# A change to a kernel

A Trainium2 kernel in Tile for eight cores. Each change is traced through the code before it is run; then its result is given, and at the end why.

## The inputs

From the reference program:

~~~python
D_MODEL = 1024
BATCH = 1
SEQ = 256
DEPTH = 2
CTX_LEN = 256
GRID_W = 64
ROPE_BASE = 10000.0
EPS = 1e-6
Q_BLOCK = 128
MLA_HEADS = 8
MLA_Q_RANK = 256
MLA_KV_RANK = 128
MLA_NOPE = 64
MLA_ROPE = 32
MLA_V = 64
MLA_QK = MLA_NOPE + MLA_ROPE
CONV_CH = 512
CONV_W = 31
GQA_HEADS = 8
GQA_KV_HEADS = 2
GQA_HD = 64
N_BRANCH = 3
IN_SIZES = (MLA_Q_RANK, MLA_KV_RANK, MLA_ROPE, 2 * CONV_CH, GQA_HEADS * GQA_HD, GQA_KV_HEADS * GQA_HD, GQA_KV_HEADS * GQA_HD, N_BRANCH * D_MODEL)
D_IN = MLA_Q_RANK + MLA_KV_RANK + MLA_ROPE + 2 * CONV_CH + GQA_HEADS * GQA_HD + 2 * GQA_KV_HEADS * GQA_HD + N_BRANCH * D_MODEL
N_EXPERTS = 16
N_GROUPS = 4
EXPERTS_PER_GROUP = N_EXPERTS // N_GROUPS
TOP_K = 2
D_EXPERT = 512
kernel_name = "hybrid_mla_conformer_gqa_moe_dit"
_drawn_inputs = setup_float32
def setup_float32(seed: int = 0) -> dict:
    key = jax.random.key(0)
    ks = jax.random.split(key, 32)
    cnt = [0]
    def nrm(shape, scale):
        k = ks[cnt[0]]
        cnt[0] += 1
        return scale * jax.random.normal(k, shape, jnp.float32)
    def gain(shape):
        return 1.0 + nrm(shape, 0.02)
    L, D, E, F = DEPTH, D_MODEL, N_EXPERTS, D_EXPERT
    return {
        'x': nrm((BATCH, SEQ, D), 1.0),
        'c': nrm((BATCH, D), 1.0),
        'ctx': nrm((BATCH, CTX_LEN, D), 1.0),
        'c_ctx': nrm((D,), 1.0),
        'w_mod': nrm((L, D, 6 * D), 0.5 * D ** -0.5),
        'b_mod': nrm((L, 6 * D), 0.02),
        'norm1_g': gain((L, D)),
        'norm2_g': gain((L, D)),
        'w_in': nrm((L, D, D_IN), D ** -0.5),
        'mla_q_norm': gain((L, MLA_Q_RANK)),
        'mla_kv_norm': gain((L, MLA_KV_RANK)),
        'mla_w_uq': nrm((L, MLA_Q_RANK, MLA_HEADS * MLA_QK), MLA_Q_RANK ** -0.5),
        'mla_w_ukv': nrm((L, MLA_KV_RANK, MLA_HEADS * (MLA_NOPE + MLA_V)), MLA_KV_RANK ** -0.5),
        'mla_q_gain': gain((L, MLA_QK)),
        'mla_k_gain': gain((L, MLA_QK)),
        'mla_w_o': nrm((L, MLA_HEADS * MLA_V, D), (MLA_HEADS * MLA_V) ** -0.5),
        'conv_w': nrm((L, CONV_W, CONV_CH), CONV_W ** -0.5),
        'conv_b': nrm((L, CONV_CH), 0.02),
        'conv_ln_g': gain((L, CONV_CH)),
        'conv_ln_b': nrm((L, CONV_CH), 0.02),
        'conv_w_o': nrm((L, CONV_CH, D), CONV_CH ** -0.5),
        'gqa_q_gain': gain((L, GQA_HD)),
        'gqa_k_gain': gain((L, GQA_HD)),
        'gqa_w_o': nrm((L, GQA_HEADS * GQA_HD, D), (GQA_HEADS * GQA_HD) ** -0.5),
        'w_out': nrm((L, D, D), D ** -0.5),
        'router_w': nrm((D, E), D ** -0.5),
        'router_bias': nrm((E,), 0.01),
        'moe_w_gate': nrm((L, E, D, F), D ** -0.5),
        'moe_w_up': nrm((L, E, D, F), D ** -0.5),
        'moe_w_down': nrm((L, E, F, D), F ** -0.5),
    }
def setup_float32(seed=0):
    import zlib
    import numpy as np
    out = dict(_drawn_inputs(seed))
    spreads = {}
    factors = {'norm1_g': 8.0,
     'mla_q_norm': 8.0,
     'mla_kv_norm': 4.573,
     'mla_q_gain': 8.0,
     'mla_k_gain': 8.0,
     'conv_b': 10.697,
     'conv_ln_g': 3.034,
     'conv_ln_b': 4.478,
     'gqa_q_gain': 8.0,
     'gqa_k_gain': 8.0}
    for name, (base, spread) in spreads.items():
        noise = np.random.default_rng([zlib.crc32(name.encode()), seed]).standard_normal(out[name].shape)
        drawn = base * np.exp(spread * noise) if base else spread * noise
        out[name] = __import__('jax').numpy.asarray(drawn.astype(out[name].dtype))
    for name, factor in factors.items():
        out[name] = (out[name] * factor).astype(out[name].dtype)
    return out
def setup_inputs():
    return {k: jnp.asarray(v).astype(jnp.bfloat16) for k, v in setup_float32(0).items()}
~~~

## The kernel

This version passes the check below. Parts that the changes do not touch are left out, as marked.

~~~python
import numpy as np
import concourse.bass as bass
from concourse import mybir
CORES = ("core_a", "core_b", "hbm")
BF = mybir.dt.bfloat16
HF = mybir.dt.float16
F32 = mybir.dt.float32
ACT = mybir.ActivationFunctionType
ALU = mybir.AluOpType
AX = mybir.AxisListType
EPS = 1e-6
GROUPS = [list(range(8))]
LNEXP = "natural_log_exp_and_others"
EXPTANH = "exp_and_others"
def input_shard_spec():
    return {
        "w_mod": (None, None, CORES),
        "b_mod": (None, CORES),
        "mla_w_uq": (None, None, CORES),
        "mla_w_ukv": (None, None, CORES),
        "mla_w_o": (None, None, CORES),
        "gqa_w_o": (None, None, CORES),
# ... lines 23 to 31 left out
def _rope_tables():
    tok = np.arange(256)
    row, col = tok // 64, tok % 64
# ... lines 35 to 54 left out
    for r in range(8):
# ... lines 56 to 58 left out
        own2[r, :, 0:64] = np.tile(c64[:, cols], (2, 1))
        own2[r, :, 64:128] = np.tile(s64[:, cols], (2, 1))
# ... lines 61 to 94 left out
def kernel(tc, ins, outs):
# ... lines 96 to 107 left out
    with es:
# ... lines 109 to 114 left out
        def mm_tile(shape, name, dt=F32):
            return psm.tile(shape, dt, name=name, tag="mm")
        def st_tile(shape, name, dt=F32):
            return pss.tile(shape, dt, name=name, tag="st")
        wq = []
        DEPTH = 3
        NDVE = 25
        hold = []
        def wload(out, in_):
            i = nc.sync.dma_start(out=out, in_=in_)
            if hold:
                tc.add_manual_dep(i.ins, hold.pop().ins.name,
                                  mybir.DependencyInfo(mybir.DependencyClass.Sync, mybir.DependencyReason.DATA),
                                  reason="exchange first")
            if len(wq) >= DEPTH:
                tc.add_manual_dep(i.ins, wq[-DEPTH].ins.name,
                                  mybir.DependencyInfo(mybir.DependencyClass.Sync, mybir.DependencyReason.DATA),
                                  reason="throttle")
            wq.append(i)
            return i
        def ag(out, in_, pattern, stream=None):
            with tc.collective(replica_groups=GROUPS, shared_outs=[out], sems=1, stream=stream) as cc:
                (recv,) = cc.sems
                inc = cc.remote_dma_broadcast_einops(out, in_, remote_sem=recv, repeat=pattern)
                cc.wait_inc(recv, inc, acquire=[out])
        def a2a(out, in_, pattern, stream=None):
            with tc.collective(replica_groups=GROUPS, shared_outs=[out], sems=1, stream=stream) as cc:
                (recv,) = cc.sems
                inc = cc.remote_dma_broadcast_einops(out, in_, remote_sem=recv, rearrange=pattern)
                cc.wait_inc(recv, inc, acquire=[out])
        nc.scalar.preload_act_table_set(LNEXP)
        rows_c = cst.tile([16, 128], BF, name="rows_c")
        nc.sync.dma_start(out=rows_c[0:8], in_=ins["c"][0].rearrange("(k p) -> k p", p=128))
        nc.sync.dma_start(out=rows_c[8:16], in_=ins["c_ctx"][:].rearrange("(k p) -> k p", p=128))
        cmat = cst.tile([128, c_all.shape[1]], F32, name="cmat")
        nc.sync.dma_start(out=cmat[:, 0:128], in_=d_all[:, 0:128])
        rows_a = cst.tile([128, 128], BF, name="rows_a")
# ... lines 152 to 158 left out
        ident_t = cst.tile([128, 128], BF, name="ident_t")
# ... lines 160 to 172 left out
        def load_mod(l):
            w = wts.tile([128, 8, 768], BF, name="wmod", tag="big")
            for j in range(4):
                wload(w[:, 2 * j:2 * j + 2], ins["w_mod"][l].rearrange("(k p) f -> p k f", p=128)[:, 2 * j:2 * j + 2])
            return w
        wmod = load_mod(0)
        xown = tmp.tile([64, 1024], BF, name="xown", tag="f2k", bufs=5)
# ... lines 180 to 182 left out
        for j in range(4):
            t = tmp.tile([128, 1024], BF, name=f"xrow{j}", tag="f2k", bufs=5)
            nc.sync.dma_start(out=t[:], in_=ins[("x", "ctx")[j // 2]][0, (j % 2) * 128:(j % 2) * 128 + 128])
            xrows.append(t)
        rows_b = cst.tile([128, 128], BF, name="rows_b")
# ... lines 188 to 193 left out
        gm = cst.tile([4, 128], BF, name="gm")
        gg = cst.tile([4, 128], BF, name="gg")
# ... lines 196 to 199 left out
        tmla = cst.tile([128, 512], F32, name="tmla")
        tgqa = cst.tile([128, 512], F32, name="tgqa")
        town = cst.tile([64, 64], F32, name="town")
        core = cst.tile([128, 320], F32, name="core")
        cosk, sink, foldq, selv = core[:, 0:64], core[:, 64:128], core[:, 128:256], core[:, 256:320]
        iota_h = cst.tile([128, 128], HF, name="iota_h")
        ones_h = cst.tile([64, 128], HF, name="ones_h")
        nc.vector.memset(ones_h[:], 1.0)
        tri_h = cst.tile([64, 128], HF, name="tri_h")
        lnsel = cst.tile([16, 128], F32, name="lnsel")
        rw = cst.tile([128, 8, 16], BF, name="rw")
        rbias_b = cst.tile([64, 16], BF, name="rbias_b")
        def load_attn(l):
            w = {}
            wi = ins["w_in"][l].rearrange("(k p) f -> p k f", p=128)
            w["cin"] = wts.tile([128, 8, 128], BF, name="wcin")
            w["lat"] = wts.tile([128, 8, 832], BF, name="wlat")
            w["gq"] = wts.tile([128, 8, 128], BF, name="wgq")
            w["gate"] = wts.tile([128, 8, 384], BF, name="wgate")
            w["uq"] = wts.tile([128, 2, 128], BF, name="wuq")
            w["ukv"] = wts.tile([128, 128], BF, name="wukv")
            w["wo2"] = wts.tile([128, 8, 128], BF, name="wo2")
            w["wco"] = wts.tile([128, 8, 128], BF, name="wco")
# ... lines 223 to 238 left out
        def partner(t, o, n, d, a=2, pin=False):
            for half in range(2):
                i = nc.vector.tensor_copy(
                    t[:, :, d:d + n].rearrange("p k (a h j) -> p k a h j", a=a, h=2)[:, :, :, half],
                    t[:, :, o:o + n].rearrange("p k (a h j) -> p k a h j", a=a, h=2)[:, :, :, 1 - half])
                if pin:
                    tc.keep_in_program_order(i)
        def load_attn2(l, w):
            wi = ins["w_in"][l].rearrange("(k p) f -> p k f", p=128)
            for j in range(3):
                wload(w["gate"][:, :, j * 128:(j + 1) * 128], wi[:, :, bass.ds(pid * 128 + 2208 + 1024 * j, 128)])
            wload(w["wo2"][0:64], ins["mla_w_o"][l].rearrange("(r p) f -> p r f", p=64))
            wload(w["wo2"][64:128], ins["gqa_w_o"][l].rearrange("(r p) f -> p r f", p=64))
            wload(w["wco"][0:64], ins["conv_w_o"][l].rearrange("(r p) f -> p r f", p=64))
            if l == 0:
                wload(w["wco"][64:128], ins["conv_w_o"][l].rearrange("(r p) f -> p r f", p=64))
        def load_out(l):
            w = wts.tile([128, 8, 1024], BF, name="wout", tag="big")
            for j in range(4):
                wload(w[:, 2 * j:2 * j + 2],
                      ins["w_out"][l].rearrange("(k p) f -> p k f", p=128)[:, 2 * j:2 * j + 2])
            return w
        def load_down(l):
            w = wts.tile([128, 8, 1024], BF, name="wd", tag="big")
            for e in range(2):
                for j in range(2):
                    wload(w[:, 4 * e + 2 * j:4 * e + 2 * j + 2],
                          ins["moe_w_down"][l, e].rearrange("(k p) f -> p k f", p=128)[:, 2 * j:2 * j + 2])
            return w
        def load_moe(l):
            w = {}
            for e in range(2):
                for nm, key in (("g", "moe_w_gate"), ("u", "moe_w_up")):
                    t = wts.tile([128, 8, 512], BF, name=f"w{nm}{e}")
                    for j in range(4):
                        wload(t[:, 2 * j:2 * j + 2], ins[key][l, e].rearrange("(k p) f -> p k f", p=128)[:, 2 * j:2 * j + 2])
                    w[nm, e] = t
            return w
        identh = cst.tile([128, 128], HF, name="identh")
        nc.vector.tensor_copy(identh[:], ident)
        epsb = cst.tile([128, 1], F32, name="epsb")
# ... lines 280 to 285 left out
        vc = cst.tile([128, 16], F32, name="vc")
        nc.vector.tensor_copy(vc[:], vc_ps[:])
        sil = cst.tile([128, 16], F32, name="sil")
# ... lines 289 to 293 left out
        s_bf = cst.tile([128, 8, 4], BF, name="s_bf")
# ... lines 295 to 299 left out
        va = cst.tile([128, 128], F32, name="va")
        nc.vector.tensor_copy(va[:], va_ps[:])
        def mod_params(l, wmod):
# ... lines 303 to 307 left out
            mine = act.tile([128, 6, 2], F32, name=f"mod_mine{l}")
# ... lines 309 to 312 left out
            allm = act.tile([128, 8, 12], F32, name=f"mod_all{l}")
# ... lines 314 to 316 left out
        def mod_finish(l, allm):
            m = allm[:].rearrange("p r f -> p (r f)").rearrange("p (j k s) -> p j k s", j=6, k=8)
            A1 = act.tile([128, 8, 2], F32, name=f"A1_{l}")
            A2 = act.tile([128, 8, 2], F32, name=f"A2_{l}")
            G1 = act.tile([128, 8, 2], F32, name=f"G1_{l}")
            for A, j, off in ((A1, 1, 28), (A2, 4, 44)):
                nc.vector.scalar_tensor_tensor(
                    out=A[:], in0=m[:, j], scalar=1.0,
                    in1=va[:, off + 8 * l:off + 8 + 8 * l].unsqueeze(2).broadcast_to([128, 8, 2]),
                    op0=ALU.add, op1=ALU.mult)
            nc.vector.tensor_scalar(G1[:], m[:, 2], 0.5, None, op0=ALU.mult)
            return dict(A1=A1[:], B1=m[:, 0], G1=G1[:], A2=A2[:], B2=m[:, 3], G2=m[:, 5])
        ssq = cst.tile([128, 5], F32, name="ssq")
        def row_norm(src, P, j, eng):
            junk = tmp.tile([128, 1024], BF, name="junk", tag="mwp", bufs=1)
            nc.scalar.activation(junk[0:P], src[0:P], ACT.Square, accum_out=ssq[0:P, j:j + 1])
            nc.scalar.activation(ssq[0:P, j:j + 1], ssq[0:P, j:j + 1], ACT.Ln, scale=1.0 / 1024, bias=epsb[0:P, 0:1])
            nc.scalar.activation(ssq[0:P, j:j + 1], ssq[0:P, j:j + 1], ACT.Exp, scale=-0.5)
            if P == 64:
                xn = act.tile([128, 1024], F32, name="xno", tag="call")
            else:
                xn = tmp.tile([128, 1024], F32, name="xn", tag="PT", bufs=2)
            eng.tensor_scalar(xn[0:P], src[0:P], ssq[0:P, j:j + 1], None, op0=ALU.mult)
            return xn
        xnT = act.tile([128, 8, 512], F32, name="xnT", tag="oall")
        def row_tile(j, xn):
            for h in range(2):
                op_ = mm_tile([128, 4, 128], "xnps")
                for k in range(4):
                    nc.tensor.transpose(op_[:, k], xn[:, (4 * h + k) * 128:(4 * h + k + 1) * 128], identf)
                if h == 0:
                    nc.scalar.copy(xnT[:, 0:4, j * 128:(j + 1) * 128], op_[:])
                else:
                    nc.vector.tensor_copy(xnT[:, 4:8, j * 128:(j + 1) * 128], op_[:])
        def rstd_from(ps, shape, name):
            r = tmp.tile(shape, F32, name=name, tag=name)
            nc.scalar.activation(r[:], ps, ACT.Ln, bias=epsb[0:shape[0], 0:1])
            nc.scalar.activation(r[:], r[:], ACT.Exp, scale=-0.5)
            return r
        def split(src, hi, lo):
            nc.scalar.copy(hi, src)
            return nc.vector.tensor_tensor(out=lo, in0=src, in1=hi, op=ALU.subtract)
        def norm_mod(A, B, ntok, parts, pre=None, table=False):
            ns = ntok // 32
            xv = xT[:, :, 0:ntok]
            t1 = tmp.tile([128, 8, ntok], F32, name="nt1", tag="f2k", bufs=5)
            if pre is None:
                sq = tmp.tile([128, 8, ntok], F32, name="nsq", tag="f2k", bufs=5)
# ... lines 365 to 368 left out
                xa = tmp.tile([128, 8, ntok], F32, name="xa", tag="f2k", bufs=5)
                nc.vector.tensor_tensor(out=xa[:].rearrange("p k (s t) -> p k s t", s=ns), in0=xv.rearrange("p k (s t) -> p k s t", s=ns),
                                        in1=A[:, :, 0:ns].unsqueeze(3).broadcast_to([128, 8, ns, 32]), op=ALU.mult)
                sqs = tmp.tile([128, ntok], F32, name="sqs", bufs=1)
# ... lines 373 to 382 left out
            h = tmp.tile([128, parts, 8, ntok], HF, name="hT", tag="hT", bufs=1)
# ... lines 384 to 389 left out
        xT = cst.tile([128, 8, 64], F32, name="xT")
# ... lines 391 to 395 left out
        xoT = act.tile([128, 8, 64], F32, name="xoT", tag="KG")
        op_ = mm_tile([128, 8, 64], "xops")
        for k in range(8):
            nc.tensor.transpose(op_[:, k], xn[0:64, k * 128:(k + 1) * 128], identf[0:64, 0:64])
# ... lines 400 to 408 left out
        def vectors():
            vb_ps = st_tile([128, 128], "vb_ps", BF)
            nc.tensor.transpose(vb_ps[:], rows_b[:], ident)
            vb = cst.tile([128, 128], F32, name="vb")
# ... lines 413 to 428 left out
            gv_ = cst.tile([128, 5, 4], F32, name="gvec")
# ... lines 430 to 441 left out
        for l in range(2):
            last = l == 1
            NQ = 256 if last else 512
            nsq = 1 if last else 2
            NP = 1 if last else 2
            WF = HF if last else F32
            idw = identh[:] if last else identf
            if last:
                _, hT = norm_mod(mods["A1"], mods["B1"], 64, 1, table=True)
                hall = act.tile([128, 8, NP, 8, 64], HF, name="hall", tag="hall")
                ag(hall[:].rearrange("p r c k n -> p r (c k n)"), hT[:].rearrange("p c k n -> p (c k n)"), "R p f -> S p R f")
                def hk(c, k, ns=2):
                    return hall[:, :, c, k].rearrange("p r (s t) -> p s r t", s=2)[:, 0:ns]
            else:
                hT = hT0
                hall = act.tile([128, 2, 8, 512], HF, name="hall0", tag="hall")
                def hk(c, k, ns=2):
                    return hall[:, c, k, 0:256 * ns]
            def proj(ps, w, ns=2):
                for c in range(NP):
                    for k in range(8):
                        nc.tensor.matmul(ps, w(k), hk(c, k, ns), start=(c == 0 and k == 0), stop=(c == NP - 1 and k == 7))
            if last:
                for t_, o_, n_ in ((wa["lat"], 384, 32), (wa["gq"], 0, 64), (wa["uq"], 64, 32)):
                    partner(t_, o_, n_, o_ + n_, pin=True)
                partner(wa["lat"], 448, 128, 704, 4, pin=True)
            else:
# ... lines 469 to 471 left out
                def hmod(k):
                    t = hts[k] = tmp.tile([128, 512], F32, name="hmod", tag="f2k", bufs=5)
                    for s in range(2):
                        ts_ = slice(256 * s, 256 * s + 256)
                        if k in (1, 4, 7):
                            nc.scalar.activation(t[:, ts_], xnT[:, k, ts_], ACT.Identity,
                                                 scale=mods["A1"][:, k, s:s + 1], bias=mods["B1"][:, k, s:s + 1])
                        else:
                            nc.vector.tensor_scalar(t[:, ts_], xnT[:, k, ts_], mods["A1"][:, k, s:s + 1],
                                                    mods["B1"][:, k, s:s + 1], op0=ALU.mult, op1=ALU.add)
                    nc.scalar.copy(hall[:, 0, k], t[:])
                def hlow(k):
                    eng = nc.gpsimd if k in (1, 4, 6) else nc.vector
                    eng.tensor_tensor(out=hall[:, 1, k], in0=hts[k][:], in1=hall[:, 0, k], op=ALU.subtract)
            if not last:
                xn2 = row_norm(xrows[2], 128, 2, nc.vector)
                row_tile(1, xn1)
            lps = st_tile([128, 7, 64], "lps")
            for b, (o, P) in enumerate(((0, 128), (128, 128), (256, 128), (384, 64), (448, 128), (704, 128), (576, 128))):
                for c in range(NP):
                    for k in range(8):
                        nc.tensor.matmul(lps[0:P, b], wa["lat"][:, k, o:o + P], hT[:, c, k],
                                         start=(c == 0 and k == 0), stop=(c == NP - 1 and k == 7))
            if not last:
                vb, gv_ = vectors()
            lsq = tmp.tile([128, 5, 64], F32, name="lsq", bufs=1)
# ... lines 498 to 505 left out
            nc.tensor.matmul(lst[0:64, 3], blkp, lsq[0:64, 3], start=True, stop=True)
            if not last:
                xn3 = row_norm(xrows[3], 128, 3, nc.vector)
                row_tile(2, xn2)
            lr = rstd_from(lst[:, 0:3], [128, 3, 64], "lr")
            lrp = rstd_from(lst[0:64, 3], [64, 64], "lrp")
            lat = act.tile([128, 6, 64], F32, name="lat")
            nc.vector.memset(lat[0:64, 3], 0.0)
            kt = tmp.tile([128, 2, 64], F32, name="kt", bufs=1)
# ... lines 515 to 523 left out
            pe1 = tmp.tile([64, 64], F32, name="pe1", bufs=1)
            nc.vector.scalar_tensor_tensor(out=pe1[:], in0=lps[0:64, 3], scalar=g_pe(l), in1=town[:], op0=ALU.mult, op1=ALU.mult)
            pe2 = tmp.tile([64, 64], F32, name="pe2", bufs=1)
# ... lines 527 to 530 left out
            latp = tmp.tile([128, NP, 6, 64], HF, name="latp", tag="latp", bufs=1)
# ... lines 532 to 535 left out
            latall = act.tile([128, 8, NP, 6, 64], HF, name="latall", tag="latall")
            ag(latall[:].rearrange("p r c k n -> p r (c k n)"), latp[:].rearrange("p c k n -> p (c k n)"), "R p f -> S p R f", stream="lat")
            def lk(c, b, ns=2):
                return latall[:, :, c, b].rearrange("p r (s t) -> p s r t", s=2)[:, 0:ns]
            hold.append(lat_done)
            load_attn2(l, wa)
            if not last:
                row_tile(3, xn3)
                hmod(0), hmod(1)
# ... lines 545 to 551 left out
            if not last:
# ... lines 553 to 556 left out
                selv_h = cst.tile([128, 64], HF, name="selv_h")
# ... lines 558 to 560 left out
                rwf = cst.tile([128, 8, 16], F32, name="rwf")
                tc.keep_in_program_order(nc.vector.tensor_copy(rwf[:], rw[:]))
                rbias = cst.tile([64, 16], F32, name="rbias")
                tc.keep_in_program_order(nc.vector.tensor_copy(rbias[:], rbias_b[:]))
            w_o = load_out(l)
            wm = load_moe(l)
            cps = mm_tile([128, NQ], "cps")
            proj(cps[:], lambda k: wa["cin"][:, k], nsq)
            CP = 64 if last else 128
            sg = tmp.tile([128, 256], F32, name="sg", tag="f1k", bufs=4)
            nc.scalar.activation(sg[0:64], cps[64:128, 0:256], ACT.Tanh, scale=0.5)
            if not last:
                nc.scalar.activation(sg[64:128], cps[64:128, 256:512], ACT.Tanh, scale=0.5)
            yp = act.tile([128, 286], F32, name="yp", tag="yp")
# ... lines 575 to 579 left out
            tc.keep_in_program_order(nc.scalar.preload_act_table_set(LNEXP))
            qps = mm_tile([128, NQ], "qps")
            proj(qps[:], lambda k: wa["gq"][:, k], nsq)
            gt = act.tile([128, 3, 512], F32, name="gt", tag="diag")
            pend, open_ = [], []
            def flush():
                while open_ and pend:
                    j = pend.pop(0)
                    i = nc.scalar.activation(gt[:, j, 0:NQ], gt[:, j, 0:NQ], ACT.Tanh, scale=0.5)
                    tc.add_manual_dep(i.ins, open_[0].ins.name,
                                      mybir.DependencyInfo(mybir.DependencyClass.NoSync, mybir.DependencyReason.SCHED_ONLY),
                                      reason="one activation table")
            def gate_steps():
                for j in range(3):
                    gps_ = mm_tile([128, NQ], "gateps")
                    for c in range(NP):
                        for k in range(8):
                            nc.tensor.matmul(gps_[:], wa["gate"][:, k, j * 128:(j + 1) * 128], hk(c, k, nsq),
                                             start=(c == 0 and k == 0), stop=(c == NP - 1 and k == 7))
                            if c == NP - 1 and k == 7:
                                nc.scalar.copy(gt[:, j, 0:NQ], gps_[:])
                                pend.append(j)
                                flush()
                            yield
            gates = gate_steps()
            def gate_run(n):
                for _ in range(n):
                    next(gates, None)
            gate_run(8 * NP)
            cacc = [act.tile([128, 256], F32, name=f"cacc{q}") for q in range(2)]
            tap = lambda w: vb[0:CP, 31 * l + w:31 * l + w + 1]
            def conv_taps(q, eng, taps):
                for n_, w in enumerate(taps):
                    if n_ == 0:
                        eng.tensor_scalar(cacc[q][0:CP], yp[0:CP, w:w + 256], tap(w), None, op0=ALU.mult)
                    elif q:
                        pt_ = tmp.tile([128, 256], F32, name="ctap", tag="f1k", bufs=4)
                        eng.tensor_scalar(pt_[0:CP], yp[0:CP, w:w + 256], tap(w), None, op0=ALU.mult)
                        eng.tensor_tensor(out=cacc[q][0:CP], in0=cacc[q][0:CP], in1=pt_[0:CP], op=ALU.add)
                    else:
                        eng.scalar_tensor_tensor(out=cacc[q][0:CP], in0=yp[0:CP, w:w + 256], scalar=tap(w), in1=cacc[q][0:CP], op0=ALU.mult, op1=ALU.add)
            def joined(b, out, eng):
                ov = out.rearrange("p (s r t) -> p s r t", s=2, r=8)
                for s_i in range(2):
                    if NP == 2:
                        eng.tensor_tensor(out=ov[:, s_i], in0=lk(0, b)[:, s_i], in1=lk(1, b)[:, s_i], op=ALU.add)
                    else:
                        eng.tensor_copy(ov[:, s_i], lk(0, b)[:, s_i])
            KG = act.tile([128, 512], WF, name="KG", tag="KG")
            joined(4, KG[:], nc.gpsimd)
            vgt = tmp.tile([128, 512], WF, name="vgt", tag="f2k", bufs=5)
            joined(5, vgt[:], nc.vector)
            KM = act.tile([128, 512], WF, name="KM", tag="KM")
# ... lines 633 to 639 left out
            for j in range(4):
                nc.tensor.matmul(vgp[:, j], vgt[:, j * 128:(j + 1) * 128], selv_h[:] if last else selv, start=True, stop=True)
            VG = act.tile([128, 4, 64], WF, name="VG", tag="VG")
            nc.vector.tensor_copy(VG[:], vgp[:])
            conv_taps(1, nc.gpsimd, range(NDVE, 31))
            def qk_norm(ps, n, P, blk, gain, tab, out, nm):
                sq = tmp.tile([128, 512], F32, name="qsq", tag="f2k", bufs=5)
# ... lines 647 to 649 left out
                r = tmp.tile([128, 512], F32, name="qr", tag="f2k", bufs=5)
# ... lines 651 to 654 left out
                else:
                    t = tmp.tile([128, 512], F32, name="qt", tag="f2k", bufs=5)
                    nc.vector.scalar_tensor_tensor(out=t[0:P, 0:n], in0=ps, scalar=gain, in1=tab[0:P, 0:n], op0=ALU.mult, op1=ALU.mult)
                    nc.vector.tensor_tensor(out=out, in0=t[0:P, 0:n], in1=r[0:P, 0:n], op=ALU.mult)
            qg0 = tmp.tile([128, 512], F32, name="qg0", tag="f2k", bufs=5)
            qk_norm(qps[:], NQ, 128, blkg, g_gq(l), tgqa, qg0[:, 0:NQ], "gq")
            qf = mm_tile([128, NQ], "qf")
            nc.tensor.matmul(qf[:], foldq, qg0[:, 0:NQ], start=True, stop=True)
            QG = act.tile([128, 512], WF, name="QG", tag="QG")
            nc.scalar.copy(QG[:, 0:NQ], qf[:])
            def v_tiles(ps, nm):
                vt = tmp.tile([64, 512], WF, name="vt", tag="f2k", bufs=5)
                nc.scalar.copy(vt[:], ps)
                tp = st_tile([128, 4, 64], "vtp", WF)
                for j in range(4):
                    nc.tensor.transpose(tp[:, j], vt[:, j * 128:(j + 1) * 128], idw[0:64, 0:64])
                V = act.tile([128, 4, 64], WF, name=nm, tag=nm)
                nc.vector.tensor_copy(V[:], tp[:])
                return V
            mkps = mm_tile([64, 512], "mkps")
            for c in range(NP):
                nc.tensor.matmul(mkps[:], wa["ukv"][:, 0:64], lk(c, 2), start=(c == 0), stop=(c == NP - 1))
            qk_norm(mkps[:], 512, 64, blkg[0:64, 0:64], g_mk(l), None, KM[0:64], "mk")
            mqps = mm_tile([128, NQ], "mqps")
            for c in range(NP):
                for k in range(2):
                    nc.tensor.matmul(mqps[:], wa["uq"][:, k], lk(c, k, nsq), start=(c == 0 and k == 0), stop=(c == NP - 1 and k == 1))
            QM = act.tile([128, 512], WF, name="QM", tag="QM")
            qk_norm(mqps[:], NQ, 128, blkm, g_mq(l), tmla, QM[:, 0:NQ], "mq")
            mvps = mm_tile([64, 512], "mvps")
            for c in range(NP):
                nc.tensor.matmul(mvps[:], wa["ukv"][:, 64:128], lk(c, 2), start=(c == 0), stop=(c == NP - 1))
            VM = v_tiles(mvps[:], "VM")
            if not last:
                modall = mod_params(1, wmod1)
                mods_next = mod_finish(1, modall)
            conv_taps(0, nc.vector, range(0, NDVE))
            cy = tmp.tile([128, 512], F32, name="cy", tag="f2k", bufs=5)
# ... lines 693 to 698 left out
            cst_sb = tmp.tile([2, 512], F32, name="cst_sb", tag="f2k", bufs=5)
            nc.vector.tensor_copy(cst_sb[:], csp[:])
            call_s = act.tile([16, 512], F32, name="call_s")
            ag(call_s[:], cst_sb[:], "R p f -> S (R p) f", stream="cst")
            def conv_norm():
                mu = st_tile([128, 512], "mu")
                nc.tensor.matmul(mu[:], lnsel[:], call_s[:], start=True, stop=True)
                musb = tmp.tile([128, 512], F32, name="musb", tag="f2k", bufs=5)
                nc.vector.tensor_copy(musb[0:CP], mu[0:CP])
                var = tmp.tile([128, 256], F32, name="var", tag="f1k", bufs=4)
                nc.vector.tensor_tensor(out=var[0:CP], in0=musb[0:CP, 0:256], in1=musb[0:CP, 0:256], op=ALU.mult)
                nc.vector.tensor_tensor(out=var[0:CP], in0=musb[0:CP, 256:512], in1=var[0:CP], op=ALU.subtract)
                nc.vector.tensor_scalar(var[0:CP], var[0:CP], 0.0, None, op0=ALU.max)
                nc.scalar.activation(var[0:CP], var[0:CP], ACT.Ln, bias=epsb[0:CP, 0:1])
                open_.append(nc.scalar.activation(var[0:CP], var[0:CP], ACT.Exp, scale=-0.5))
                flush()
                cn = tmp.tile([128, 256], F32, name="cn", tag="f1k", bufs=4)
                nc.vector.tensor_tensor(out=cn[0:CP], in0=cyf[0:CP], in1=musb[0:CP, 0:256], op=ALU.subtract)
                nc.vector.tensor_tensor(out=cn[0:CP], in0=cn[0:CP], in1=var[0:CP], op=ALU.mult)
                hgb = tmp.tile([128, 2], F32, name="hgb")
                nc.vector.tensor_scalar(hgb[:, 0:1], vb[:, 64 + l:65 + l], 0.5, None, op0=ALU.mult)
                nc.vector.tensor_scalar(hgb[:, 1:2], vb[:, 66 + l:67 + l], 0.5, None, op0=ALU.mult)
                z2 = tmp.tile([128, 256], F32, name="z2", tag="f1k", bufs=4)
                nc.vector.tensor_scalar(z2[0:CP], cn[0:CP], hgb[0:CP, 0:1], hgb[0:CP, 1:2], op0=ALU.mult, op1=ALU.add)
                tz = tmp.tile([128, 256], F32, name="tz", tag="f1k", bufs=4)
                nc.scalar.activation(tz[0:CP], z2[0:CP], ACT.Tanh)
                nc.vector.scalar_tensor_tensor(out=cn[0:CP], in0=tz[0:CP], scalar=1.0, in1=z2[0:CP], op0=ALU.add, op1=ALU.mult)
                csb = tmp.tile([128, NP, 256], HF, name="csb", tag="csb", bufs=1)
                if NP == 2:
                    split(cn[0:CP], csb[0:CP, 0], csb[0:CP, 1])
                else:
                    nc.scalar.copy(csb[0:CP, 0], cn[0:CP])
                call = act.tile([128, 8, NP, 256], HF, name="call", tag="call")
                ag(call[0:CP].rearrange("p r c n -> p r (c n)"), csb[0:CP].rearrange("p c n -> p (c n)"), "R p f -> S p R f", stream="conv")
                return call
            osb = act.tile([128, NP, 512], HF, name="osb", tag="osb")
            oall = act.tile([128, 8, NP, NQ], HF, name="oall", tag="oall")
            units = [(br, qs, qt) for br in range(2) for qs in range(nsq) for qt in range(2)]
            heads = ((QG, KG, VG), (QM, KM, VM))
            live = {}
            def scores(br, qs, qt):
                Q, K, V = heads[br]
                k0 = 0 if qs == 0 else 2
                nk = 4 - k0
                q0 = qs * 256 + qt * 128
                sps = mm_tile([128, 512], "sps")
                nc.tensor.matmul(sps[:, 0:nk * 128], Q[:, q0:q0 + 128], K[:, k0 * 128:512], start=True, stop=True)
                nm = tmp.tile([128, 1], F32, name="nm")
                nc.vector.tensor_reduce(out=nm[:], in_=sps[:, 0:nk * 128], axis=AX.X, op=ALU.max, negate=True)
                Pm = tmp.tile([128, 512], WF, name="Pm", tag="f2k", bufs=5)
                sm = tmp.tile([128, 1], F32, name="sm")
                nc.scalar.activation(Pm[:, 0:nk * 128], sps[:, 0:nk * 128], ACT.Exp, bias=nm[:, 0:1], accum_out=sm[:, 0:1])
                rs = tmp.tile([128, 1], F32, name="rs")
                nc.vector.reciprocal(rs[:], sm[:])
                nc.vector.tensor_scalar(Pm[:, 0:nk * 128], Pm[:, 0:nk * 128], rs[:, 0:1], None, op0=ALU.mult)
                return Pm
            def values(br, qs, qt, Pm):
                Q, K, V = heads[br]
                p0 = 64 if br == 0 else 0
                k0 = 0 if qs == 0 else 2
                nk = 4 - k0
                if qt == 0:
                    live["PT"] = tmp.tile([128, 4, 256], WF, name="PT", tag="PT", bufs=2)
                    if qs == 0:
                        live["ops"] = mm_tile([128, 512], "ops")
                PT, ops_ = live["PT"], live["ops"]
                tps = st_tile([128, 4, 128], "tps", WF)
                for j in range(nk):
                    nc.tensor.transpose(tps[:, j], Pm[:, j * 128:(j + 1) * 128], idw)
                (nc.scalar.copy if qt else nc.vector.tensor_copy)(PT[:, 0:nk, qt * 128:(qt + 1) * 128], tps[:, 0:nk])
                if qt == 0:
                    return
                for j in range(nk):
                    nc.tensor.matmul(ops_[p0:p0 + 64, qs * 256:(qs + 1) * 256], V[:, k0 + j], PT[:, j], start=(j == 0), stop=(j == nk - 1))
                if qs == nsq - 1:
                    pr = slice(p0, p0 + 64)
                    if NP == 2:
                        split(ops_[pr], osb[pr, 0], osb[pr, 1])
                    else:
                        nc.vector.tensor_copy(osb[pr, 0, 0:NQ], ops_[pr, 0:NQ])
                    src = osb[pr, 0, 0:256] if last else osb[pr].rearrange("p c n -> p (c n)")
                    ag(oall[pr].rearrange("p r c n -> p r (c n)"), src, "R p f -> S p R f", stream=f"o{br}")
            steps = 16 * NP // len(units)
            prev = None
            for n_, u in enumerate(units):
                Pm = scores(*u)
                gate_run(steps)
                if prev is not None:
                    values(*prev)
                prev = (*u, Pm)
                if n_ == len(units) // 2 - 1:
                    call = conv_norm()
            values(*prev)
            gate_run(100)
            pc = [mm_tile([128, 256], f"pc{s}") for s in range(nsq)]
            for r in range(8):
                for c in range(NP):
                    for s in range(nsq):
                        nc.tensor.matmul(pc[s][:], wa["wco"][64 * s:64 * s + 64, r], call[64 * s:64 * s + 64, r, c],
                                         start=(r == 0 and c == 0), stop=(r == 7 and c == NP - 1))
            pb = mm_tile([128, NQ], "pb")
            pa = mm_tile([128, NQ], "pa")
            for ps_, pr in ((pb, slice(64, 128)), (pa, slice(0, 64))):
                for r in range(8):
                    for c in range(NP):
                        nc.tensor.matmul(ps_[:], wa["wo2"][pr, r], oall[pr, r, c], start=(r == 0 and c == 0), stop=(r == 7 and c == NP - 1))
            m0 = tmp.tile([128, 512], F32, name="m0", tag="f2k", bufs=5)
            m1 = tmp.tile([128, 512], F32, name="m1", tag="f2k", bufs=5)
            for s in range(nsq):
                nc.vector.scalar_tensor_tensor(out=m1[:, 256 * s:256 * s + 256], in0=gt[:, 1, 256 * s:256 * s + 256], scalar=1.0, in1=pc[s][:], op0=ALU.add, op1=ALU.mult)
            nc.vector.scalar_tensor_tensor(out=m0[:, 0:NQ], in0=gt[:, 2, 0:NQ], scalar=1.0, in1=pb[:], op0=ALU.add, op1=ALU.mult)
            nc.vector.tensor_tensor(out=m1[:, 0:NQ], in0=m0[:, 0:NQ], in1=m1[:, 0:NQ], op=ALU.add)
            m2 = tmp.tile([128, 512], F32, name="m2", tag="f2k", bufs=5)
            nc.vector.scalar_tensor_tensor(out=m2[:, 0:NQ], in0=gt[:, 0, 0:NQ], scalar=1.0, in1=pa[:], op0=ALU.add, op1=ALU.mult)
            mg = tmp.tile([128, 512], WF, name="mg", tag="f2k", bufs=5)
            nc.vector.tensor_tensor(out=mg[:, 0:NQ], in0=m2[:, 0:NQ], in1=m1[:, 0:NQ], op=ALU.add)
            NT = 32 * nsq
            mown = act.tile([128, 8, 64], WF, name="mown", tag="QM")
            if last:
                a2a(mown[:, :, 0:32], mg[:, 0:256].rearrange("p (r t) -> p r t", r=8), "R p S t -> S p R t")
            else:
                a2a(mown[:].rearrange("p r (s t) -> p r s t", s=2), mg[:].rearrange("p (s r t) -> p s r t", s=2, r=8), "R p s S t -> S p R s t")
            wops = mm_tile([128, 8, NT], "wops")
            if NP == 2:
                mwp = tmp.tile([128, 2, 8, 64], HF, name="mwp", tag="mwp", bufs=1)
                split(mown[:], mwp[:, 0], mwp[:, 1])
                mparts = [mwp[:, 0], mwp[:, 1]]
            else:
                mparts = [mown[:, :, 0:NT]]
            tc.keep_in_program_order(nc.scalar.preload_act_table_set(LNEXP))
            for dt in range(8):
                for c in range(NP):
                    for k in range(8):
                        nc.tensor.matmul(wops[:, dt], w_o[:, k, dt * 128:(dt + 1) * 128], mparts[c][:, k],
                                         start=(c == 0 and k == 0), stop=(c == NP - 1 and k == 7))
            def residual(ps, G, k0, k1):
                d = tmp.tile([128, 8, 64], F32, name="resd", tag="f2k", bufs=5)
                dv = d[:, k0:k1, 0:NT].rearrange("p k (s t) -> p k s t", s=nsq)
                nc.vector.tensor_tensor(out=dv, in0=ps.rearrange("p k (s t) -> p k s t", s=nsq),
                                        in1=G[:, k0:k1, 0:nsq].unsqueeze(3).broadcast_to([128, k1 - k0, nsq, 32]), op=ALU.mult)
                nc.vector.tensor_tensor(out=xT[:, k0:k1, 0:NT], in0=xT[:, k0:k1, 0:NT], in1=d[:, k0:k1, 0:NT], op=ALU.add)
            residual(wops[:], mods["G1"], 0, 8)
            h2f, h2p = norm_mod(mods["A2"], mods["B2"], NT, 1)
            h2 = h2p[:, 0]
            tmps = st_tile([128, 4, 128], "tmps", HF)
            for k in range(8):
                b = 64 * (k // 4)
                nc.tensor.transpose(tmps[b:b + NT, k % 4], h2[:, k], identh[:])
            h2tm = act.tile([128, 512], HF, name="h2tm", tag="KM")
            if last:
                nc.gpsimd.memset(h2tm[:], 0.0)
            nc.scalar.copy(h2tm[0:NT], tmps[0:NT].rearrange("p k n -> p (k n)"))
            nc.vector.tensor_copy(h2tm[64:64 + NT], tmps[64:64 + NT].rearrange("p k n -> p (k n)"))
            h2g = act.tile([128, 8, 4, 128], HF, name="h2g", tag="hall")
            ag(h2g[:].rearrange("p r k n -> p r (k n)"), h2tm[:], "R p f -> S p R f")
            rps = st_tile([64, 16], "rps")
            for k in range(8):
                nc.tensor.matmul(rps[0:NT], h2f[:, k], rwf[:, k], start=(k == 0), stop=(k == 7))
            s_ = tmp.tile([64, 16], F32, name="rs_s")
            hold.append(nc.scalar.activation(s_[0:NT], rps[0:NT], ACT.Tanh, scale=0.5))
            wd = load_down(l)
            S = s_[0:NT]
            nc.vector.tensor_scalar(S, S, 0.5, 0.5, op0=ALU.mult, op1=ALU.add)
            rt = tmp.tile([64, 64], F32, name="rt")
            T = rt[0:NT]
            sl = T[:, 0:16]
            nc.vector.tensor_tensor(out=sl, in0=S, in1=rbias[0:NT], op=ALU.add)
            ev = sl.rearrange("p (g a b) -> p g a b", g=4, a=2)
            hi = T[:, 16:24].rearrange("p (g a) -> p g a", g=4)
            lo = T[:, 24:32].rearrange("p (g a) -> p g a", g=4)
            nc.vector.tensor_tensor(out=hi, in0=ev[:, :, :, 0], in1=ev[:, :, :, 1], op=ALU.max)
            nc.vector.tensor_tensor(out=lo, in0=ev[:, :, :, 0], in1=ev[:, :, :, 1], op=ALU.min)
            top = T[:, 32:36]
            sec = T[:, 36:40]
            u = T[:, 40:44]
            nc.vector.tensor_tensor(out=top, in0=hi[:, :, 0], in1=hi[:, :, 1], op=ALU.max)
            nc.vector.tensor_tensor(out=sec, in0=hi[:, :, 0], in1=hi[:, :, 1], op=ALU.min)
            nc.vector.tensor_tensor(out=u, in0=lo[:, :, 0], in1=lo[:, :, 1], op=ALU.max)
            nc.vector.tensor_tensor(out=sec, in0=sec, in1=u, op=ALU.max)
            gsc = T[:, 44:48]
            nc.vector.tensor_tensor(out=gsc, in0=top, in1=sec, op=ALU.add)
            gmx = T[:, 48:49]
            nc.vector.tensor_reduce(out=gmx, in_=gsc, axis=AX.X, op=ALU.max)
            nc.vector.tensor_scalar(gsc, gsc, gmx, None, op0=ALU.is_ge)
            msk = rt[0:NT, 16:32]
            nc.vector.tensor_tensor(out=msk.rearrange("p (g e) -> p g e", g=4), in0=sl.rearrange("p (g e) -> p g e", g=4),
                                    in1=sec.unsqueeze(2).broadcast_to([NT, 4, 4]), op=ALU.is_ge)
            nc.vector.tensor_tensor(out=msk.rearrange("p (g e) -> p g e", g=4), in0=msk.rearrange("p (g e) -> p g e", g=4),
                                    in1=gsc.unsqueeze(2).broadcast_to([NT, 4, 4]), op=ALU.mult)
            nc.vector.tensor_tensor(out=S, in0=S, in1=msk, op=ALU.mult)
            nc.vector.tensor_reduce(out=gmx, in_=S, axis=AX.X, op=ALU.add)
            nc.vector.reciprocal(gmx, gmx)
            comb = tmp.tile([64, 16], F32, name="comb")
            nc.vector.tensor_scalar(comb[0:NT], S, gmx, None, op0=ALU.mult)
            cdp = st_tile([128, 16], "cdp")
            nc.tensor.matmul(cdp[:], fold[0:NT, :], comb[0:NT], start=True, stop=True)
            cd = tmp.tile([128, 16], F32, name="cd")
            nc.vector.tensor_copy(cd[:], cdp[:])
            wsel = act.tile([128, 8, 2], F32, name="wsel")
            a2a(wsel[:], cd[:].rearrange("p (s e) -> p s e", s=8), "R p S e -> S p R e", stream="ct")
            TN = 8 * NT
            CAP = TN // 4
            W2 = 2 * CAP
            mask = tmp.tile([128, 8, 2], HF, name="mask")
            nc.vector.tensor_scalar(mask[:], wsel[:], 0.0, None, op0=ALU.is_gt)
            w05 = tmp.tile([128, 16], F32, name="w05")
            nc.vector.tensor_scalar(w05[:], wsel[:].rearrange("p r e -> p (r e)"), 0.5, None, op0=ALU.mult)
            pp = st_tile([128, 8, 2], "pp")
            nc.tensor.matmul(pp[:], tri_h[0:NT], mask[0:NT], start=True, stop=False)
            for d in range(1, 8):
                nc.tensor.matmul(pp[:, d:8], ones_h[0:NT], mask[0:NT, 0:8 - d], start=False, stop=(d == 7))
            posm = tmp.tile([128, 16], F32, name="posm")
            hold.append(nc.vector.tensor_tensor(out=posm[:], in0=pp[:].rearrange("p r e -> p (r e)"), in1=mask[:].rearrange("p r e -> p (r e)"), op=ALU.mult))
            if last:
                hold.pop()
            else:
                wa = load_attn(1)
            cnt = tmp.tile([128, 1], mybir.dt.int32, name="cnt")
            nc.vector.tensor_reduce(out=cnt[:], in_=pp[:].rearrange("p r e -> p (r e)"), axis=AX.X, op=ALU.max)
            mo = act.tile([128, 8192], HF, name="mo", tag="oall")
            outT = mo[:, 0:8 * TN].rearrange("p (k n) -> p k n", k=8)
            xg = mo[:, 4096:4096 + 8 * W2].rearrange("p (k n) -> p k n", k=8)
            ysb = mo[:, 6144:8192].rearrange("p (e n) -> p e n", e=2)
            def expert_chunk(j):
                io = iota_h[:, 0:CAP]
                if j:
                    ioj = tmp.tile([128, 128], HF, name="ioj")
                    nc.vector.tensor_scalar(ioj[:, 0:CAP], io, float(CAP * j), None, op0=ALU.add)
                    io = ioj[:, 0:CAP]
                ohw = act.tile([128, 2, 4096 // 2], HF, name="ohw", tag="call")
                oh = ohw[:, 0, 0:16 * CAP].rearrange("p (r n) -> p r n", r=8)
                ow = ohw[0:64, 1, 0:16 * CAP].rearrange("p (r n) -> p r n", r=8)
                for c in range(16):
                    nc.vector.tensor_scalar(oh[:, c // 2, (c % 2) * CAP:(c % 2 + 1) * CAP], io, posm[:, c:c + 1], None, op0=ALU.is_equal)
                gp = [mm_tile([128, 512 // W2, W2], f"gp{q}") for q in range(0, 8 * W2, 512)]
                per = 512 // W2
                for k in range(4):
                    for r in range(8):
                        for h in range(2):
                            kk = 4 * h + k
                            nc.tensor.matmul(gp[kk // per][:, kk % per], h2g[64 * h:64 * h + NT, r, k], oh[64 * h:64 * h + NT, r],
                                             start=(r == 0), stop=(r == 7))
                for q, t in enumerate(gp):
                    (nc.scalar.copy if q % 2 else nc.vector.tensor_copy)(xg[:, q * per:(q + 1) * per], t[:])
                for c in range(16):
                    nc.gpsimd.tensor_scalar(ow[0:NT, c // 2, (c % 2) * CAP:(c % 2 + 1) * CAP], io[0:NT], posm[0:NT, c:c + 1], w05[0:NT, c:c + 1],
                                            op0=ALU.is_equal, op1=ALU.mult)
                he = act.tile([128, 2, 4, 128], HF, name="he", tag="QG")
                for e in range(2):
                    pg = mm_tile([128, 4, CAP], "pg")
                    pu = mm_tile([128, 4, CAP], "pu")
                    for ps_, nm in ((pg, "g"), (pu, "u")):
                        for f in range(4):
                            for k in range(8):
                                nc.tensor.matmul(ps_[:, f], wm[nm, e][:, k, f * 128:(f + 1) * 128], xg[:, k, e * CAP:(e + 1) * CAP],
                                                 start=(k == 0), stop=(k == 7))
                    th = tmp.tile([128, 512], F32, name="th", tag="f2k", bufs=5)
                    thv = th[:, 0:4 * CAP].rearrange("p (f n) -> p f n", f=4)
                    nc.scalar.activation(thv, pg[:], ACT.Tanh, scale=0.5)
                    nc.vector.scalar_tensor_tensor(out=thv, in0=thv, scalar=1.0, in1=pg[:], op0=ALU.add, op1=ALU.mult)
                    nc.vector.tensor_tensor(out=he[:, e, :, 0:CAP], in0=thv, in1=pu[:], op=ALU.mult)
                sc = act.tile([128, 2, 512], HF, name="sc", tag="KG")
                ro = CAP if last else 0
                for e in range(2):
                    sp_ = st_tile([128, 8, 64], "scps", HF)
                    for r in range(8):
                        nc.tensor.transpose(sp_[ro * e:ro * e + CAP, r, 0:NT], ow[0:NT, r, e * CAP:(e + 1) * CAP], identh[0:NT, 0:NT])
                    dst = sc[ro * e:ro * e + CAP, 0 if last else e, 0:TN].rearrange("p (r n) -> p r n", r=8)
                    (nc.scalar.copy if e else nc.vector.tensor_copy)(dst, sp_[ro * e:ro * e + CAP, :, 0:NT])
                for e in range(2):
                    for hf in range(2):
                        yp_ = mm_tile([128, 512], "yps")
                        yo = yp_[ro * e:ro * e + CAP]
                        for f in range(4):
                            nc.tensor.matmul(yo, he[:, e, f, 0:CAP], wd[:, 4 * e + f, hf * 512:(hf + 1) * 512], start=(f == 0), stop=(f == 3))
                        (nc.scalar.copy if hf else nc.vector.tensor_copy)(ysb[ro * e:ro * e + CAP, 0 if last else e, hf * 512:(hf + 1) * 512], yo)
                NE = 1 if last else 2
                for dt in range(8):
                    po = mm_tile([128, TN], "po")
                    for e in range(NE):
                        nc.tensor.matmul(po[:], ysb[:, e, dt * 128:(dt + 1) * 128], sc[:, e, 0:TN], start=(e == 0), stop=(e == NE - 1))
                    if j:
                        nc.vector.tensor_tensor(out=outT[:, dt], in0=outT[:, dt], in1=po[:], op=ALU.add)
                    elif dt % 2:
                        nc.scalar.copy(outT[:, dt], po[:])
                    else:
                        nc.vector.tensor_copy(outT[:, dt], po[:])
            expert_chunk(0)
            nmax = nc.values_load(cnt[127:128, 0:1], min_val=0, max_val=TN,
                                  skip_runtime_bounds_check_because="a count of tokens, only compared")
            with tc.If(nmax > CAP):
                for j in range(1, 4):
                    expert_chunk(j)
            for half in range(2):
                ov = outT[:, 4 * half:4 * half + 4]
                rc = act.tile([128, 8, 4, 64], HF, name=f"rc{half}", tag=("latall", "hall")[half])
                rv = rc[:].rearrange("p r k n -> p (r k n)")[:, 0:32 * NT].rearrange("p (r k n) -> p r k n", r=8, k=4)
                a2a(rv, ov.rearrange("p k (r n) -> p k r n", r=8), "R p k S n -> S p R k n", stream=f"moe{half}")
                sps_ = st_tile([128, 4, 64], "sumps")
                spv = sps_[:].rearrange("p k n -> p (k n)")[:, 0:4 * NT]
                for r in range(8):
                    nc.tensor.matmul(spv, identh[:], rv[:, r].rearrange("p k n -> p (k n)"), start=(r == 0), stop=(r == 7))
                residual(spv.rearrange("p (k n) -> p k n", k=4), mods["G2"], half * 4, half * 4 + 4)
            if not last:
                mods = mods_next
        xb = tmp.tile([128, 8, 32], BF, name="xb", tag="f1k", bufs=4)
        nc.vector.tensor_copy(xb[:], xT[:, :, 0:32])
        fps = st_tile([32, 1024], "fps", BF)
        for k in range(8):
            nc.tensor.transpose(fps[:, k * 128:(k + 1) * 128], xb[:, k], ident)
        fin = tmp.tile([32, 1024], BF, name="fin", tag="PT", bufs=2)
        nc.vector.tensor_copy(fin[:], fps[:])
        fall = wts.tile([32, 8, 1024], BF, name="fall", tag="big")
        ag(fall[:], fin[:], "R p f -> S p R f")
        nc.sync.dma_start(out=outs[0][0].rearrange("(r p) f -> p r f", r=8), in_=fall[:])
~~~

## The check

Each version is built for the chip and then run in the instruction-level simulator with its race detector on. The run must end, and the outputs must be finite and agree with the reference within bounds. A version can fail by a data race, a semaphore race, a deadlock, NaN or inf, wrong values, a read of memory that it has not written, or a refusal by the build. The simulator fills memory that was never written with NaN and refuses most reads of bytes that still belong to an earlier tile. Tile gives a tile its slot at its first write; tiles of one tag take their slots in the order in which the code first writes them, while other ready work may be reordered; a deadlock over slots is found when the kernel is built.

## Change 1, to the kernel above

~~~diff
--- before.py
+++ after.py
@@ -897,7 +897,7 @@
             wsel = act.tile([128, 8, 2], F32, name="wsel")
             a2a(wsel[:], cd[:].rearrange("p (s e) -> p s e", s=8), "R p S e -> S p R e", stream="ct")
             TN = 8 * NT
-            CAP = TN // 4
+            CAP = TN // 8
             W2 = 2 * CAP
             mask = tmp.tile([128, 8, 2], HF, name="mask")
             nc.vector.tensor_scalar(mask[:], wsel[:], 0.0, None, op0=ALU.is_gt)
@@ -933,8 +933,8 @@
                 gp = [mm_tile([128, 512 // W2, W2], f"gp{q}") for q in range(0, 8 * W2, 512)]
                 per = 512 // W2
                 for k in range(4):
-                    for r in range(8):
-                        for h in range(2):
+                    for h in range(2):
+                        for r in range(8):
                             kk = 4 * h + k
                             nc.tensor.matmul(gp[kk // per][:, kk % per], h2g[64 * h:64 * h + NT, r, k], oh[64 * h:64 * h + NT, r],
                                              start=(r == 0), stop=(r == 7))
@@ -976,7 +976,7 @@
                 for dt in range(8):
                     po = mm_tile([128, TN], "po")
                     for e in range(NE):
-                        nc.tensor.matmul(po[:], ysb[:, e, dt * 128:(dt + 1) * 128], sc[:, e, 0:TN], start=(e == 0), stop=(e == NE - 1))
+                        nc.tensor.matmul(po[:], ysb[0:(2*CAP if last else CAP), e, dt * 128:(dt + 1) * 128], sc[0:(2*CAP if last else CAP), e, 0:TN], start=(e == 0), stop=(e == NE - 1))
                     if j:
                         nc.vector.tensor_tensor(out=outT[:, dt], in0=outT[:, dt], in1=po[:], op=ALU.add)
                     elif dt % 2:
@@ -987,7 +987,7 @@
             nmax = nc.values_load(cnt[127:128, 0:1], min_val=0, max_val=TN,
                                   skip_runtime_bounds_check_because="a count of tokens, only compared")
             with tc.If(nmax > CAP):
-                for j in range(1, 4):
+                for j in range(1, 8):
                     expert_chunk(j)
             for half in range(2):
                 ov = outT[:, 4 * half:4 * half + 4]
~~~

### Trace

1. The hunks, in order.
   - `CAP = TN // 8` halves the chunk. Layer 0: NT=64, TN=512, CAP 128→64, W2 256→128. Layer 1: NT=32, TN=256, CAP 64→32, W2 128→64. It reaches `gp`, `per`, `xg`, `oh`, `ow`, `he`, `pg`, `pu`, `sc`, `ysb`, `ro` and the `tc.If` bound.
   - The gather nest becomes k, h, r instead of k, r, h. It touches `gp` (tag "mm").
   - The `po` matmul reads `ysb` and `sc` on partitions 0:CAP, or 0:2*CAP when last.
   - The overflow loop runs j = 1..7.

2. Coverage of slots. Chunks j=0..7 span 8*CAP = TN positions: 512 in layer 0, 256 in layer 1. `float(CAP * j)` plus iota reaches at most 511 (448+63), exact in fp16. Each (token, expert) position falls in one chunk, so the sums in `outT` lose no assignment. The `range(1, 8)` line closes this.

3. Does `po` read unwritten bytes? Layer 0: `ro`=0, `sc[0:64, e]` and `ysb[0:64, e]` are written for both e, over columns 0:512 of `sc` and 0:1024 of `ysb`. The read is 0:64. Layer 1: `ro`=32, e=0 writes partitions 0:32, e=1 writes 32:64, plane 0; the read is 0:64 with NE=1. All rows are written under the same names first. Rows 64:128, now unwritten, are no longer read.

4. Are the outputs at partition 32 legal? `sp_[32:64]` and `yp_[32:64]` start at 32, a legal column tile by the Trainium skill's TensorE page, and M=32 fits. The copies into `sc[32:64]` and `ysb[32:64]` keep the same partitions. Each e has its own `sp_` and `yp_`.

5. Space inside `mo`. Layer 0: `outT` takes 0:4096, `xg` takes 4096:5120, `ysb` 6144:8192. Layer 1: `outT` 0:2048, `xg` 4096:4608. Only `xg` shrinks, and the views stay disjoint.

6. `gp` in layer 0. `range(0, 1024, 512)` gives 2 tiles, `[128, 4, 128]` fp32, 2 KiB each, one bank. per=4, so kk//4 = h. First trip k=0: h=0 puts kk=0 in gp[0], h=1 puts kk=4 in gp[1]. Last trip k=3: kk=3 in gp[0], kk=7 in gp[1]. Row range 0:64 always writes gp[0], 64:128 always gp[1].

7. `gp` in layer 1. `range(0, 512, 512)` gives one tile, `[128, 8, 64]` fp32 = 2048 bytes, one bank; per=8. All eight kk land in gp[0]. Do the accumulation groups clear each other? With r innermost, kk runs r=0..7 to its stop before the next start. The start clears bits over the bank, but the earlier groups are finished and keep their data. The new nest closes that question, and the copy `xg[:, 0:8]` takes the whole tile.

8. Which array rows write that one bank? The operands are `h2g[64 * h:64 * h + NT, r, k]` and the matching `oh`, NT=32. h=0 uses partitions 0:32, row tile 0; h=1 uses 64:96, row tile 64. At k=0 the r=7 matmul of kk=0 is followed directly by the r=0 matmul of kk=4: disjoint row tiles, same bank, all four quadrants (M=128). The same switch happens from kk=4 to kk=1, and so on to kk=7, seven switches in all.

9. Does something order them? Both are TensorE instructions, with no semaphore between them and no other engine's step in between. The Trainium skill's TensorE page says matmuls in different row groups run concurrently, starting about 4 ns apart. Its PSUM page says different row tiles may not access one bank at the same time, that software must synchronize them, and that measured overlaps raise a collision. In-order completion does not prevent the overlap. Tile gives two TensorE instructions queue order only and leaves just this case to the kernel. Before the change, layer 1 had W2=128 and per=4, so kk//4 = h kept the row tiles in two banks. That separation is lost; the reorder serializes groups, not row tiles.

10. Other places. `po` uses rows 0:64 only. `pg`, `pu` contract 128 rows. `scps` transposes use rows 0:NT only. None adds a second row tile in a bank. The omitted constants tables do not bear on this.

11. Forecast: values, coverage and legality hold. The fault is layer 1's gather, met in `expert_chunk(0)` whatever the routing: unsynchronized writes from row tiles 0 and 64 into one PSUM bank. A PSUM bank conflict is expected from the race detector.

Verdict before the run: it fails with a data race (chance of passing: 20 in 100).

### Result

The version failed with a data race.

~~~text
concourse.bass_interp.WorkerRaceCondition: Worker process crashed during simulation: 1 (exit code 1), 2 (exit code 1), 3 (exit code 1), 4 (exit code 1), 5 (exit code 1), 6 (exit code 1), 7 (exit code 1), 8 (exit code 1)
Worker 1 raised bass_rust.PsumBankConflict: PSUM bank conflict (core 0): PE WRITE(gp0_4758) and the earlier PE WRITE(gp0_4758) both use PSUM bank 1, partitions 0-31, and nothing orders them: the earlier instruction is PE instruction #2221 and engine PE is only synchronized with PE instructions through #2173. PSUM collision: two Tensor Engine matmuls from different row tiles (stationary operands at SBUF partitions 0 and 64, tiling mode 32x128) write the same PSUM bank quadrant (partitions 0-127 and 0-127) without ordering. The PE array runs different row tiles of one tiling mode concurrently; o [cut]
Prior Instruction I-4766 :  PE Matmult wait:S[DVE_88]>=612 out=[dt.float32@gp0_4758_set:[[512, 128], [1, 64]]] in=[dt.float16@ohw_4741_set+448:[[4096, 32], [1, 64]], dt.float16@h2g_4674_set+3584:[[4096, 32], [1, 128]]] start_tensor_calc=False stop_tensor_calc=True tile_size=(32, 128) tile_position=(0, 0) ldweights=False  layer=timed_kernel
Current Instruction I-4767 :  PE Matmult out=[dt.float32@gp0_4758_set+256:[[512, 128], [1, 64]]] in=[dt.float16@ohw_4741_set+262144:[[4096, 32], [1, 64]], dt.float16@h2g_4674_set+262144:[[4096, 32], [1, 128]]] start_tensor_calc=True stop_tensor_calc=False tile_size=(32, 128) tile_position=(64, 0) ldweights=False  layer=timed_kernel
Prior Instruction Traceback:
File "kernel.py", line 986, in kernel
expert_chunk(0)
File "kernel.py", line 939, in expert_chunk
nc.tensor.matmul(gp[kk // per][:, kk % per], h2g[64 * h:64 * h + NT, r, k], oh[64 * h:64 * h + NT, r],
~~~

## Trying a fix

Steps 8 and 9 found it: I-4766 (tile_position (0, 0), kk=0, r=7) and I-4767 ((64, 0), kk=4, r=0) are layer 1's `gp` matmuls, both in gp0_4758, bank 1. Each h needs its own tile: two tiles, `per` 4, so `kk // per` equals h.

~~~diff
--- before.py
+++ after.py
@@ -931,6 +931,6 @@
                 for c in range(16):
                     nc.vector.tensor_scalar(oh[:, c // 2, (c % 2) * CAP:(c % 2 + 1) * CAP], io, posm[:, c:c + 1], None, op0=ALU.is_equal)
-                gp = [mm_tile([128, 512 // W2, W2], f"gp{q}") for q in range(0, 8 * W2, 512)]
-                per = 512 // W2
+                gp = [mm_tile([128, 4, W2], f"gp{q}") for q in range(2)]
+                per = 4
                 for k in range(4):
                     for h in range(2):
~~~

Layer 0 keeps two [128, 4, 128] tiles. Layer 1 gets two [128, 4, 64] tiles, 1 KiB each, in separate slots padded to a bank, so row tiles 0 and 64 no longer share one. The tile count is again that of the passing kernel, and the copies fill `xg[:, 0:4]` and `xg[:, 4:8]`. Remaining risks are the outputs at partition 32 and the overflow chunks, likely taken now that CAP is 64 and 32, with fp16 sums; both look sound. Chance of passing: 86 in 100.

The patched version passed the check.

The patch cures the fault: layer 1's two row tiles now write two banks, and no wait is added. It gives up only that layer's packing of all eight groups into one bank. The try's sentence on the tile count holds for layer 1 alone: the passing kernel had four `gp` tiles in layer 0 (`W2` = 256), where the patched one has two. The pass bears out the legality of the outputs at partition 32, but does not show whether the overflow chunks ran, and the patched version was not run on a chip.

## Why change 1 failed

The rule that decides is on the skill's PSUM page: different row tiles may not write one bank at once, and software must order them. TensorE queue order does not.

Before the change, `W2` = 128 in layer 1 gave `per` = 4, so the row tiles had separate banks.

A chip would be harmed: that page measured error 1004 for such writes at four or more fp32 columns, and these have 64. This kernel was not run on one.

The trace in hindsight. The forecast was right. Step 9 decided it, built on step 7's one tile and step 8's row tiles 0 and 64, and the pair in the message is the first of the seven switches of step 8.

Step 2's "at most 511 (448+63)" is a guess, since the filling of `iota_h` is left out. `posm` is zero where the mask is zero, so numbering likely starts at 1 and reaches 512, also exact in fp16; coverage is unaffected.

The patched version differs from the failing one only in the `gp` and `per` lines, so its pass is consistent with steps 2 to 5. For step 2 that is weaker support, since the result does not say whether any chunk after the first ran.

To carry over. When a size constant sets how many matmul outputs share a PSUM tile, recompute the tile count for every layer, and check that operands starting at different SBUF row tiles (here 0 and 64) of one tiling mode still write different banks or quadrants, or are ordered by more than the queue; finishing one accumulation group before the next does not order row tiles.
